# A change to a kernel

A Trainium2 kernel in Tile for eight cores. Each change is traced through the code before it is run; then its result is given, and at the end why.

## The inputs

From the reference program:

~~~python
D_MODEL = 1024
BATCH = 1
SEQ = 1024
DEPTH = 2
CHUNK = 64
LEFT_CHUNKS = 8
BAND = LEFT_CHUNKS + 1
ATTN_HEAD_DIM = 64
ATTN_HEADS = D_MODEL // ATTN_HEAD_DIM
MAX_REL = 256
DN_HEAD_DIM = 128
DN_HEADS = D_MODEL // DN_HEAD_DIM
DN_WIDTH = DN_HEADS * DN_HEAD_DIM
CONV_K = 4
D_FF = 4 * D_MODEL
EPS = 1e-6
N_MIXERS = 2
N_ATTN_LAYERS = (DEPTH + 1) // 2
N_DN_LAYERS = DEPTH // 2
kernel_name = "hybrid_chunk_attn_gated_deltanet_encoder"
_drawn_inputs = setup_float32
def setup_float32(seed: int = 0) -> dict:
    key = jax.random.key(0)
    ks = jax.random.split(key, 18)
    f32 = jnp.float32
    def nrm(k, shape, fan_in, gain=1.0):
        return jax.random.normal(k, shape, f32) * (gain * fan_in ** -0.5)
    def gains(k, shape):
        return 1.0 + 0.02 * jax.random.normal(k, shape, f32)
    NA, NB = N_ATTN_LAYERS, N_DN_LAYERS
    x = jax.random.normal(ks[0], (BATCH, SEQ, D_MODEL), f32)
    attn_norm = gains(ks[1], (NA, D_MODEL))
    attn_w_qkv = nrm(ks[2], (NA, D_MODEL, 3 * D_MODEL), D_MODEL)
    attn_rel_bias = 0.1 * jax.random.normal(ks[3], (NA, ATTN_HEADS, 2 * MAX_REL + 1), f32)
    attn_w_o = nrm(ks[4], (NA, D_MODEL, D_MODEL), D_MODEL)
    dn_norm = gains(ks[5], (NB, D_MODEL))
    dn_w_in = nrm(ks[6], (NB, D_MODEL, 4 * DN_WIDTH + 2 * DN_HEADS), D_MODEL)
    dn_conv_w = nrm(ks[7], (NB, CONV_K, 3 * DN_WIDTH), CONV_K)
    dn_a_log = jnp.log(jax.random.uniform(ks[8], (NB, DN_HEADS), f32, 1.0, 16.0))
    dt = jnp.exp(jax.random.uniform(ks[9], (NB, DN_HEADS), f32,
                                    math.log(1e-3), math.log(1e-1)))
    dn_dt_bias = dt + jnp.log(-jnp.expm1(-dt))
    dn_head_norm = gains(ks[10], (NB, DN_HEAD_DIM))
    dn_w_o = nrm(ks[11], (NB, DN_WIDTH, D_MODEL), DN_WIDTH)
    mlp_norm = gains(ks[12], (DEPTH, D_MODEL))
    mlp_w_up = nrm(ks[13], (DEPTH, D_MODEL, D_FF), D_MODEL)
    mlp_w_down = nrm(ks[14], (DEPTH, D_FF, D_MODEL), D_FF, gain=0.5)
    final_norm = gains(ks[15], (D_MODEL,))
    return {"x": x, "attn_norm": attn_norm, "attn_w_qkv": attn_w_qkv,
            "attn_rel_bias": attn_rel_bias, "attn_w_o": attn_w_o,
            "dn_norm": dn_norm, "dn_w_in": dn_w_in, "dn_conv_w": dn_conv_w,
            "dn_a_log": dn_a_log, "dn_dt_bias": dn_dt_bias, "dn_head_norm": dn_head_norm,
            "dn_w_o": dn_w_o, "mlp_norm": mlp_norm, "mlp_w_up": mlp_w_up,
            "mlp_w_down": mlp_w_down, "final_norm": final_norm}
def setup_float32(seed=0):
    import zlib
    import numpy as np
    out = dict(_drawn_inputs(seed))
    spreads = {}
    factors = {'attn_norm': 8.0,
     'attn_rel_bias': 5.131,
     'dn_norm': 3.475,
     'dn_head_norm': 16.223,
     'mlp_norm': 3.303,
     'final_norm': 8.173}
    for name, (base, spread) in spreads.items():
        noise = np.random.default_rng([zlib.crc32(name.encode()), seed]).standard_normal(out[name].shape)
        drawn = base * np.exp(spread * noise) if base else spread * noise
        out[name] = __import__('jax').numpy.asarray(drawn.astype(out[name].dtype))
    for name, factor in factors.items():
        out[name] = (out[name] * factor).astype(out[name].dtype)
    return out
def setup_inputs():
    return {k: jnp.asarray(v).astype(jnp.bfloat16) for k, v in setup_float32(0).items()}
~~~

## The kernel

This version passes the check below. Parts that the changes do not touch are left out, as marked.

~~~python
import concourse.bass as bass
import concourse.tile as tile
from concourse import mybir
_N = 8
_AX = ("core_a", "core_b", "hbm")
BF = mybir.dt.bfloat16
F16 = mybir.dt.float16
F32 = mybir.dt.float32
AF = mybir.ActivationFunctionType
ALU = mybir.AluOpType
X = mybir.AxisListType.X
NEG = -1.0e30
EPS = 1e-6
def input_shard_spec():
    return {
        "attn_rel_bias": (None, _AX, None),
        "dn_a_log": (None, _AX),
        "dn_dt_bias": (None, _AX),
    }
def kernel(tc, ins, outs):
    nc = tc.nc
    out = outs[0]
    pid = nc.sync.partition_id()
    P = 128
    GROUPS = [list(range(_N))]
# ... lines 26 to 28 left out
    RING = 8
    cpool = tc.alloc_tile_pool(name="const", bufs=1)
    wpool = tc.alloc_tile_pool(name="wring", bufs=RING)
    def ctile(shape, dt, name, bufs=1, tag=None):
        return cpool.tile(shape, dt, name=name, tag=tag or name, bufs=bufs)
    nc.scalar.preload_act_table_set("natural_log_exp_and_others")
    last_dma = [None]
    def wload(kind, layer, c):
        t = wpool.tile([P, 4096], BF, name="wchunk", tag="wchunk")
# ... lines 38 to 55 left out
    identB = ctile([P, P], BF, "identB")
# ... lines 57 to 67 left out
    ap_ = tc.alloc_tile_pool(name="attn", bufs=1)
    def atile(shape, dt, name, bufs=1):
        return ap_.tile(shape, dt, name=name, tag=name, bufs=bufs)
    pa = tc.alloc_tile_pool(name="psA", bufs=1, space=bass.MemoryType.PSUM)
    def pstile(shape, dt, tag, bufs):
        return pa.tile(shape, dt, name=tag, tag=tag, bufs=bufs)
    def warm(ps, rhs, n):
        for _ in range(n):
            nc.tensor.matmul(ps, lhsT=warmB[:, 0:P], rhs=rhs, start=True, stop=True)
# ... lines 77 to 80 left out
    def load_x(t):
        nc.sync.dma_start(out=x_sb[t][:], in_=x_in[t * P:(t + 1) * P, :])
    def load_wq(w):
        nc.sync.dma_start(out=wq_raw[:, w, :, :],
                          in_=wqkv_in[:, bass.ds(pid * P + w * 1024, P)].rearrange("(b p) n -> p b n", p=P))
# ... lines 86 to 91 left out
    def load_bias():
        for h in range(2):
            src = relsb[0:1, h, 129:130]
            src = bass.AP(tensor=src.tensor, offset=src.offset, ap=[list(src.ap[0]), [1, P], [1, 640]])
            nc.sync.dma_start(out=Fb[:, h, :], in_=src)
        nc.gpsimd.memset(Fb[0:64, :, 0:64], NEG)
        nc.gpsimd.memset(Fb[64:128, :, 576:640], NEG)
# ... lines 99 to 119 left out
    wdn = ctile([P, 8, 514], F16, "wdn")
    ab2 = ctile([P, 2], BF, "ab2")
# ... lines 122 to 140 left out
    V = atile([P, 8, P], F16, "V")
# ... lines 142 to 144 left out
    o_all = ctile([P, 1024], BF, "o_all")
    ssq = atile([P, 8], F32, "ssq")
    rs8 = atile([P, 8], F32, "rs8")
    def transpose_tile(t):
        junk = atile([P, 1024], BF, "junk", 2)
        nc.scalar.activation(out=junk[:], in_=x_sb[t][:], func=AF.Square, accum_out=ssq[:, t:t + 1])
        tp = pstile([P, 8, P], BF, "m", 4)
        for b in range(8):
            nc.tensor.transpose(tp[:, b, :], x_sb[t][:, b * P:(b + 1) * P], identB[:])
        nc.vector.tensor_copy(hT[t // 4][:, :, (t % 4) * P:(t % 4 + 1) * P], tp[:])
    def vec_prep():
        vps = pstile([P, 1024], BF, "m", 4)
        nc.tensor.transpose(vps[:, 0:8], rowsA[:], identB[0:8, 0:8])
        nc.vector.tensor_copy(vecA[:], vps[:, 0:8])
        for w in (1, 0, 2):
            (nc.gpsimd if w == 2 else nc.vector).tensor_tensor(
                out=wq[:, w, :, :], in0=wq_raw[:, w, :, :], in1=vecA[:].unsqueeze(2).to_broadcast([P, 8, P]),
                op=ALU.mult)
    def vec_rest():
        vps = pstile([P, 1024], BF, "m", 4)
        nc.tensor.transpose(vps[:, 0:37], rows[0:37, :], identB[0:37, 0:37])
        nc.vector.tensor_copy(vecs[:, 0:37], vps[:, 0:37])
    def stats(i):
        sl = slice(4 * i, 4 * i + 4)
        nc.scalar.activation(out=rs8[:, sl], in_=ssq[:, sl], func=AF.Ln, scale=1.0 / 1024, bias=epsc[:])
        nc.scalar.activation(out=rs8[:, sl], in_=rs8[:, sl], func=AF.Exp, scale=-0.5)
        D = atile([P, 4, P], F32, "D", 2)
        (nc.gpsimd if i else nc.vector).tensor_tensor(out=D[:], in0=identF[:].unsqueeze(1).to_broadcast([P, 4, P]),
                                in1=rs8[:, sl].unsqueeze(2).to_broadcast([P, 4, P]), op=ALU.mult)
        ps = pstile([P, 512], F32, "m", 4)
        nc.tensor.matmul(ps[:], lhsT=onesF[:], rhs=D[:].rearrange("p a b -> p (a b)"), start=True, stop=True)
        rb = atile([P, 512], F32, "rb", 2)
        nc.scalar.copy(rb[:], ps[:])
        return rb
# ... lines 179 to 194 left out
        for hf in range(2):
# ... lines 196 to 205 left out
    def scores(t, h):
        kb0 = max(0, t - 4)
        n = t - kb0 + 1
        S = pstile([P, 1024], F32, "s", 2)
# ... lines 210 to 224 left out
    def flip(t, h, Pm):
        n = t - max(0, t - 4) + 1
        tp = pstile([P, 8, P], F16, "m", 4)
        for i in range(n):
            nc.tensor.transpose(tp[:, i, :], Pm[:, i * P:(i + 1) * P], identH[:])
        PT = atile([P, 5, P], F16, "PT", 3)
        nc.vector.tensor_copy(PT[:, 0:n, :], tp[:, 0:n, :])
        return PT
    ops, o_tok = {}, {}
    def values(t, h, PT, rr):
        kb0 = max(0, t - 4)
        n = t - kb0 + 1
        if h == 0:
            ops[t] = pstile([P, P], F32, "m", 4)
            o_tok[t] = atile([P, P], BF, "o_tok", 2)
        sl = slice(h * 64, h * 64 + 64)
        for i in range(n):
            nc.tensor.matmul(ops[t][:, sl], lhsT=PT[:, i, :], rhs=V[:, kb0 + i, sl], start=(i == 0), stop=(i == n - 1))
        nc.scalar.mul(o_tok[t][:, sl], ops[t][:, sl], rr[:])
    def collect(t):
        tp = pstile([P, P], BF, "m", 4)
        nc.tensor.transpose(tp[:], o_tok[t][:], identB[:])
        nc.vector.tensor_copy(o_all[:, t * P:(t + 1) * P], tp[:])
# ... lines 248 to 293 left out
    def a2a(dst, src):
        with tc.collective(replica_groups=GROUPS, shared_outs=[dst], sems=1) as cc:
            (recv,) = cc.sems
            cc.remote_dma_broadcast_einops(dst, src, remote_sem=recv, rearrange="R p (S t) -> S p R t")
            return cc.wait_inc(recv, 16, acquire=[dst])
    oT = ctile([P, 8, P], BF, "oT")
    a2a(oT[:], o_all[:])
    pb = tc.alloc_tile_pool(name="psB", bufs=8, space=bass.MemoryType.PSUM, reuse_waits="tile")
    def bank(shape=None, dt=F32):
        return pb.tile(shape or [P, 512], dt, name="bk", tag="bk", bufs=8)
    wps = bank()
    warm(wps[:], o_all[:, 512:1024], 8)
    def out_proj(wt, oT_, resT, vm, nm_):
        xnT = ctile([P, 8, P], F32, nm_ + "T")
        xwT = ctile([P, 8, P], BF, nm_ + "w")
        sq = ctile([P, 8, P], BF, nm_ + "sq")
        for g in range(2):
            sl = slice(g * 4, g * 4 + 4)
            ps = bank([P, 4, P])
            for cb in range(4):
                c = g * 4 + cb
                for f in range(8):
                    nc.tensor.matmul(ps[:, cb, :], lhsT=wt[f // 4][:, f % 4, c * P:(c + 1) * P], rhs=oT_[:, f, :],
                                     start=(f == 0), stop=(f == 7))
            nc.vector.tensor_tensor(out=xnT[:, sl, :], in0=ps[:], in1=resT[:, sl, :], op=ALU.add)
            nc.vector.tensor_tensor(out=xwT[:, sl, :], in0=xnT[:, sl, :],
                                    in1=vm[:, sl].unsqueeze(2).to_broadcast([P, 4, P]), op=ALU.mult)
            nc.scalar.square(sq[:, sl, :], xnT[:, sl, :])
        return xnT, xwT, sq
    def mlp_up(layer, xwT, r2=None):
        aT = ctile([P, 32, P], BF, "aT")
        for c in range(8):
            if c >= len(up_t[layer]):
                up_t[layer].append(wload("up", layer, c))
            wt = up_t[layer][c]
            ps = bank([P, 4, P])
            for f in range(4):
                for b in range(8):
                    nc.tensor.matmul(ps[:, f, :], lhsT=wt[:, b, f * P:(f + 1) * P], rhs=xwT[:, b, :],
                                     start=(b == 0), stop=(b == 7))
            r = ctile([P, 4, P], BF, "relu", 3)
            nc.scalar.activation(out=r[:], in_=ps[:], func=AF.Relu)
            r_ = r
            if r2 is not None:
                r_ = ctile([P, 4, P], BF, "relu2", 2)
                nc.gpsimd.tensor_tensor(out=r_[:], in0=r[:], in1=r2[:].unsqueeze(1).to_broadcast([P, 4, P]),
                                        op=ALU.mult)
            nc.vector.tensor_tensor(out=aT[:, c * 4:(c + 1) * 4, :], in0=r[:], in1=r_[:], op=ALU.mult)
        return aT
    x1T, x1w, sq1 = out_proj(wo_t, oT, xT, v_m0, "x1")
    ssp = bank([P, P])
    for b in range(8):
        nc.tensor.matmul(ssp[:], lhsT=onesB[:], rhs=sq1[:, b, :], start=(b == 0), stop=(b == 7))
    r2 = ctile([P, P], F32, "r2")
    nc.vector.tensor_scalar(out=r2[:], in0=ssp[:], scalar1=1.0 / 1024, scalar2=EPS, op0=ALU.mult, op1=ALU.add)
    nc.vector.reciprocal(r2[:], r2[:])
    aT = mlp_up(0, x1w, r2)
    yb = [bank([P, 4, P]) for _ in range(2)]
    dts_ = [wload("down", 0, c) for c in range(8)]
    order = [(c, f, cb) for c in range(6) for f in range(4) for cb in range(8)]
    order += [(c, f, qd * 2 + cb) for qd in range(4) for c in (6, 7) for f in range(4) for cb in range(2)]
    x2T = ctile([P, 8, P], F32, "x2T")
    sq2 = ctile([P, 8, P], BF, "x1sq")
    ssp = bank([P, P])
    def x2_quarter(qd):
        sl = slice(qd * 2, qd * 2 + 2)
        nc.vector.tensor_tensor(out=x2T[:, sl, :], in0=yb[qd // 2][:, (qd % 2) * 2:(qd % 2) * 2 + 2, :],
                                in1=x1T[:, sl, :], op=ALU.add)
        nc.scalar.square(sq2[:, sl, :], x2T[:, sl, :])
    def x2_stat(qd):
        for b in range(2 * qd, 2 * qd + 2):
            nc.tensor.matmul(ssp[:], lhsT=onesB[:], rhs=sq2[:, b, :], start=(b == 0), stop=(b == 7))
    for n_, (c, f, cb) in enumerate(order):
        ff = c * 4 + f
        nc.tensor.matmul(yb[cb // 4][:, cb % 4, :], lhsT=dts_[c][:, f, cb * P:(cb + 1) * P], rhs=aT[:, ff, :],
                         start=(ff == 0 and cb % 4 == 0), stop=(ff == 31), skip_group_check=True)
        if n_ >= 192 and n_ % 16 == 15:
            x2_quarter((n_ - 192) // 16)
            if n_ >= 224:
                x2_stat((n_ - 224) // 16)
    x2_stat(2)
    x2_stat(3)
    rd = ctile([P, P], F32, "rd")
    nc.scalar.activation(out=rd[:], in_=ssp[:], func=AF.Ln, scale=1.0 / 1024, bias=epsc[:])
    nc.scalar.activation(out=rd[:], in_=rd[:], func=AF.Exp, scale=-0.5)
    hown = [ctile([P, 4, P], BF, "hown%d" % g) for g in range(2)]
    for g in range(2):
        sl = slice(g * 4, g * 4 + 4)
        nc.vector.tensor_tensor(out=hown[g][:], in0=x2T[:, sl, :],
                                in1=rd[:].unsqueeze(1).to_broadcast([P, 4, P]), op=ALU.mult)
    dp = tc.alloc_tile_pool(name="dn", bufs=1, reuse_waits="tile")
    def dtile(shape, dt, name, bufs=1):
        return dp.tile(shape, dt, name=name, tag=name, bufs=bufs)
# ... lines 387 to 390 left out
    jgt = dtile([P, P], BF, "jgt")
    nc.gpsimd.tensor_tensor(out=jgt[:], in0=jge[:], in1=identB[:], op=ALU.subtract)
    utF = dtile([P, P], F32, "utF")
    nc.gpsimd.tensor_copy(utF[:], jge[:])
# ... lines 395 to 400 left out
    nc.gpsimd.memset(blk[:, 7, :], 1.0)
    nc.gpsimd.tensor_copy(blk[:, 0, :], identB[:])
    for l in range(1, 7):
        b = 1 << l
# ... lines 405 to 414 left out
    half = dtile([P, 8], F32, "half")
# ... lines 416 to 419 left out
    for w in range(3):
        p_ = dtile([P, 1027], BF, "pr%d" % w)
        nc.gpsimd.memset(p_[:, 0:3], 0.0)
        pr.append(p_)
    hg = [dtile([P, 8, 4, P], BF, "hg%d" % g) for g in range(2)]
    with tc.collective(replica_groups=GROUPS, shared_outs=[t[:] for t in hg], sems=2) as cc:
        for g in range(2):
            cc.remote_dma_broadcast_einops(hg[g][:], hown[g][:], remote_sem=cc.sems[g], repeat="R p b t -> S p R b t")
        for g in range(2):
            agw = cc.wait_inc(cc.sems[g], 16, acquire=[hg[g][:]])
    wps = bank()
    warm(wps[:], hown[0][:].rearrange("p a b -> p (a b)"), 24)
    def wload_late(*a):
        t = wload(*a)
        tc.add_manual_dep(last_dma[0].ins, agw.ins.name,
                          mybir.DependencyInfo(mybir.DependencyClass.Sync, mybir.DependencyReason.DATA),
                          reason="gather first")
        return t
    wo2 = [wload_late("wo2", 0, c) for c in range(2)]
    up_t[1] = [wload_late("up", 1, c) for c in range(RING - 2)]
    zs = ctile([P, 8, P], BF, "zs", tag="x1w")
    ab = dtile([P, 8, 2], F32, "ab")
    def zab(q):
        zps = bank([P, 2, 130])
        for k in range(2):
            for b in range(8):
                nc.tensor.matmul(zps[:, k, :], lhsT=hg[b // 4][:, 2 * q + k, b % 4, :], rhs=wdn[:, b, 384:514],
                                 start=(b == 0), stop=(b == 7))
        nc.vector.tensor_copy(ab[:, 2 * q:2 * q + 2, :], zps[:, :, 128:130])
        nc.scalar.copy(zs[:, 2 * q:2 * q + 2, :], zps[:, :, 0:128])
    for q in range(4):
        zab(q)
    abf = dtile([P, 2], F32, "abf")
    nc.vector.tensor_copy(abf[:], ab2[:])
    nega = dtile([P, 1], F32, "nega")
    nc.scalar.activation(out=nega[:], in_=abf[:, 0:1], func=AF.Exp)
    nc.vector.tensor_scalar(out=nega[:], in0=nega[:], scalar1=-1.0, scalar2=None, op0=ALU.mult)
    av = dtile([P, 8], F32, "av")
    nc.vector.tensor_scalar(out=av[:], in0=ab[:, :, 0], scalar1=abf[:, 1:2], scalar2=None, op0=ALU.add)
    aneg = dtile([P, 8], F32, "aneg")
    nc.vector.scalar_tensor_tensor(out=aneg[:], in0=av[:], scalar=-1.0, in1=av[:], op0=ALU.mult, op1=ALU.min)
    nc.scalar.activation(out=aneg[:], in_=aneg[:], func=AF.Exp)
    nc.scalar.activation(out=aneg[:], in_=aneg[:], func=AF.Ln, bias=1.0)
    nc.vector.scalar_tensor_tensor(out=av[:], in0=av[:], scalar=0.0, in1=aneg[:], op0=ALU.max, op1=ALU.add)
    g = dtile([P, 8], F32, "g")
    nc.vector.tensor_scalar(out=g[:], in0=av[:], scalar1=nega[:], scalar2=None, op0=ALU.mult)
    beta = dtile([P, 8], F32, "beta")
    nc.scalar.activation(out=beta[:], in_=ab[:, :, 1], func=AF.Exp, scale=-1.0)
    nc.vector.tensor_scalar(out=beta[:], in0=beta[:], scalar1=1.0, scalar2=None, op0=ALU.add)
    nc.vector.reciprocal(beta[:], beta[:])
    gcc = dtile([P, 8], F32, "gcc")
    dti = dtile([P, 8, P], BF, "dti")
    egr = dtile([P, 8, P], BF, "egr")
    gl = dtile([P, 8], F32, "gl")
    egc = dtile([P, 8], F32, "egc")
    kdc = dtile([P, 8], F32, "kdc")
    egl = dtile([P, 8], F32, "egl")
    def decay():
        gps = bank([P, 512])
        nc.tensor.matmul(gps[:, 0:8], lhsT=utF[:], rhs=g[:], start=True, stop=True)
        nc.vector.tensor_copy(gcc[:], gps[:, 0:8])
        yield
        for hf in range(2):
            sl = slice(hf * 4, hf * 4 + 4)
            ps = bank([P, 4, P])
            for k in range(4):
                c = hf * 4 + k
                nc.tensor.matmul(ps[:, k, :], lhsT=g[:, c:c + 1].to_broadcast([P, P]), rhs=utF[:], start=True, stop=True)
            nc.vector.tensor_copy(gl[:, sl], ps[:, :, P - 1])
            nc.scalar.activation(out=egr[:, sl, :], in_=ps[:], func=AF.Exp)
            dif = ctile([P, 4, P], F32, "dif", tag="xT")
            for k in range(4):
                c = hf * 4 + k
                nc.vector.scalar_tensor_tensor(out=dif[:, k, :], in0=ps[:, k, :], scalar=gcc[:, c:c + 1], in1=mcap[:],
                                               op0=ALU.subtract, op1=ALU.min)
            nc.scalar.activation(out=dti[:, sl, :], in_=dif[:], func=AF.Exp)
            yield
        nc.scalar.activation(out=egc[:], in_=gcc[:], func=AF.Exp)
        nc.vector.tensor_tensor(out=kdc[:], in0=gl[:], in1=gcc[:], op=ALU.subtract)
        nc.scalar.activation(out=kdc[:], in_=kdc[:], func=AF.Exp)
        nc.scalar.activation(out=egl[:], in_=gl[:], func=AF.Exp)
        yield
    G = 4
    T = 256
    o_dn = ctile([P, 1024], BF, "o_dn", tag="o_all")
    St = [None]
    W2 = [P, 2, P]
    def zgate(q):
        sl = slice(2 * q, 2 * q + 2)
        zt = dtile(W2, BF, "zt", 2)
        nc.scalar.activation(out=zt[:], in_=zs[:, sl, :], func=AF.Tanh, scale=0.5)
        nc.vector.scalar_tensor_tensor(out=zs[:, sl, :], in0=zt[:], scalar=1.0, in1=zs[:, sl, :], op0=ALU.add,
                                       op1=ALU.mult)
    def group(gi):
        ch = slice(2 * gi, 2 * gi + 2)
        s2 = [None] * 3
        sqr = [None] * 3
        for w in (1, 0, 2):
            ps = bank(W2)
            for b in range(8):
                nc.tensor.matmul(ps[:], lhsT=wdn[:, b, w * P:(w + 1) * P], rhs=hg[b // 4][:, ch, b % 4, :], start=(b == 0), stop=(b == 7))
            nc.scalar.copy(pr[w][:, 3 + gi * T:3 + (gi + 1) * T].rearrange("p (a t) -> p a t", a=2), ps[:])
            yield
        for w in (1, 0, 2):
            ps = bank([P, T])
            for j in range(4):
                nc.tensor.matmul(ps[:], lhsT=cdiag[:, w, j, :], rhs=pr[w][:, gi * T + j:gi * T + j + T],
                                 start=(j == 0), stop=(j == 3))
            th = dtile([P, T], BF, "th", 4)
            nc.scalar.activation(out=th[:], in_=ps[:], func=AF.Tanh, scale=0.5)
            s2[w] = dtile([P, T], BF, "s2_%d" % w, 4)
            nc.vector.scalar_tensor_tensor(out=s2[w][:], in0=th[:], scalar=1.0, in1=ps[:], op0=ALU.add, op1=ALU.mult)
            if w < 2:
                sqr[w] = dtile([P, T], BF, "sqr%d" % w, 3)
                nc.scalar.square(sqr[w][:], s2[w][:])
            yield
        qs, ks, vs = s2
        skp = bank([P, 4])
        for w in (1, 0):
            for k in range(2):
                nc.tensor.matmul(skp[:, w * 2 + k:w * 2 + k + 1], lhsT=sqr[w][:, k * P:(k + 1) * P],
                                 rhs=onesB[:, 0:1], start=True, stop=True)
        skh = dtile([P, 4], F32, "skh", 2)
        nc.vector.tensor_scalar(out=skh[:], in0=skp[:], scalar1=4 * EPS, scalar2=None, op0=ALU.add)
        r2c = dtile([P, 4], F32, "r2c", 2)
        nc.vector.reciprocal(r2c[:], skh[:])
        sc = dtile([P, 2], F32, "sc", 4)
        nc.vector.tensor_tensor(out=sc[:], in0=beta[:, ch], in1=r2c[:, 2:4], op=ALU.mult)
        nsc = dtile([P, 2], F32, "nsc", 4)
        nc.vector.tensor_scalar(out=nsc[:], in0=sc[:], scalar1=-1.0, scalar2=None, op0=ALU.mult)
        srt = dtile([P, 4], F32, "srt", 4)
        nc.gpsimd.tensor_tensor(out=srt[:], in0=skh[:], in1=half[:, 0:4], op=ALU.pow)
        vsc = dtile([P, 2], F32, "vsc", 4)
        nc.vector.tensor_scalar(out=vsc[:], in0=srt[:, 2:4], scalar1=0.5, scalar2=None, op0=ALU.mult)
        fq = dtile([P, 2], F32, "fq", 4)
        nc.vector.scalar_tensor_tensor(out=fq[:], in0=srt[:, 0:2], scalar=DNS, in1=r2c[:, 0:2], op0=ALU.mult,
                                       op1=ALU.mult)
        ps = bank([P, 2, 2, P])
        for k in range(2):
            ksl = slice(k * P, (k + 1) * P)
            nc.tensor.matmul(ps[:, 0, k, :], lhsT=ks[:, ksl], rhs=ks[:, ksl], start=True, stop=True)
            nc.tensor.matmul(ps[:, 1, k, :], lhsT=ks[:, ksl], rhs=qs[:, ksl], start=True, stop=True)
        NT = dtile(W2, BF, "NT", 4)
        for k in range(2):
            nc.vector.scalar_tensor_tensor(out=NT[:, k, :], in0=ps[:, 0, k, :], scalar=sc[:, k:k + 1],
                                           in1=dti[:, 2 * gi + k, :], op0=ALU.mult, op1=ALU.mult)
        mt = dtile(W2, BF, "mt", 4)
        nc.vector.tensor_tensor(out=mt[:], in0=NT[:], in1=lm[:, 0, :].unsqueeze(1).to_broadcast(W2), op=ALU.mult)
        Y = dtile(W2, BF, "Y", 4)
        nc.vector.tensor_tensor(out=Y[:], in0=identB[:].unsqueeze(1).to_broadcast(W2), in1=mt[:], op=ALU.subtract)
        cts = []
        for l in range(1, 7):
            ct = dtile(W2, BF, "ct", 18)
            nc.gpsimd.tensor_tensor(out=ct[:], in0=NT[:], in1=lm[:, l, :].unsqueeze(1).to_broadcast(W2), op=ALU.mult)
            cts.append(ct)
        qkT = dtile(W2, BF, "qkT", 4)
        nc.vector.tensor_tensor(out=qkT[:], in0=ps[:, 1, :, :], in1=dti[:, ch, :], op=ALU.mult)
        yield
        ps = bank(W2, BF)
        for k in range(2):
            nc.tensor.transpose(ps[:, k, :], Y[:, k, :], identB[:])
        Xm = dtile(W2, BF, "X", 4)
        nc.vector.tensor_copy(Xm[:], ps[:])
        ps = bank([P, 4, P], BF)
        for k in range(2):
            nc.tensor.transpose(ps[:, k, :], vs[:, k * P:(k + 1) * P], identB[:])
            nc.tensor.transpose(ps[:, 2 + k, :], ks[:, k * P:(k + 1) * P], identB[:])
        rhs = dtile([P, 2, 2 * P], BF, "rhs", 4)
        kd = dtile(W2, BF, "kd", 4)
        for k in range(2):
            c = 2 * gi + k
            nc.scalar.mul(rhs[:, k, 0:P], ps[:, k, :], vsc[:, k:k + 1])
            nc.scalar.mul(rhs[:, k, P:2 * P], ps[:, 2 + k, :], egc[:, c:c + 1])
            nc.scalar.mul(kd[:, k, :], ps[:, 2 + k, :], kdc[:, c:c + 1])
        qeg = dtile(W2, BF, "qeg", 4)
        nc.gpsimd.tensor_tensor(out=qeg[:], in0=qs[:].rearrange("p (c t) -> p c t", c=2), in1=egr[:, ch, :],
                                op=ALU.mult)
        eglI = dtile(W2, BF, "eglI", 4)
        nc.gpsimd.tensor_tensor(out=eglI[:], in0=identB[:].unsqueeze(1).to_broadcast(W2),
                                in1=egl[:, ch].unsqueeze(2).to_broadcast(W2), op=ALU.mult)
        yield
        zgate(gi)
        yield
        for l in range(1, 7):
            b = 1 << l
            ct = cts[l - 1]
            ps = bank(W2)
            for k in range(2):
                nc.tensor.matmul(ps[:, k, :], lhsT=ct[:, k, :], rhs=Xm[:, k, :], start=True, stop=True)
            T1 = dtile(W2, BF, "T1", 6)
            nc.scalar.copy(T1[:], ps[:])
            yield
            ps = bank([P, 2, 2, 64])
            Xv = Xm[:].rearrange("p c (n two b) -> p (c n) two b", two=2, b=b)
            Yv = Y[:].rearrange("p c (n two b) -> p (c n) two b", two=2, b=b)
# ... lines 615 to 624 left out
                                        in1=ps[:, 0, :, :].rearrange("p c (n b) -> p (c n) b", b=b), op=ALU.subtract)
            nc.vector.tensor_tensor(out=Yv[:, :, 1, :], in0=Yv[:, :, 1, :],
                                    in1=ps[:, 1, :, :].rearrange("p c (n b) -> p (c n) b", b=b), op=ALU.subtract)
            yield
        ps = bank([P, 2, 2 * P])
        for k in range(2):
            nc.tensor.matmul(ps[:, k, :], lhsT=Y[:, k, :], rhs=rhs[:, k, :], start=True, stop=True)
        uw = dtile([P, 2, 2 * P], BF, "uw", 4)
        for k in range(2):
            nc.scalar.mul(uw[:, k, P:2 * P], ps[:, k, P:2 * P], nsc[:, k:k + 1])
            nc.vector.tensor_scalar(out=uw[:, k, 0:P], in0=ps[:, k, 0:P], scalar1=sc[:, k:k + 1], scalar2=None,
                                    op0=ALU.mult)
        yield
        ps = bank([P, 2, 2, P])
        for k in range(2):
            nc.tensor.matmul(ps[:, 0, k, :], lhsT=identB[:], rhs=eglI[:, k, :], start=True, stop=False)
            nc.tensor.matmul(ps[:, 0, k, :], lhsT=uw[:, k, P:2 * P], rhs=kd[:, k, :], start=False, stop=True)
        for k in range(2):
            nc.tensor.matmul(ps[:, 1, k, :], lhsT=identB[:], rhs=qeg[:, k, :], start=True, stop=False)
            nc.tensor.matmul(ps[:, 1, k, :], lhsT=uw[:, k, P:2 * P], rhs=qkT[:, k, :], start=False, stop=True)
        AQ = dtile([P, 2, 2, P], BF, "AQ", 4)
        nc.vector.tensor_copy(AQ[:, 0], ps[:, 0])
        nc.scalar.copy(AQ[:, 1], ps[:, 1])
        yield
        ob = bank(W2)
        for k in range(2):
            c = 2 * gi + k
            S0 = St[-1]
            if c < 7:
                ps = bank([P, P])
                nc.tensor.matmul(ps[:], lhsT=kd[:, k, :], rhs=uw[:, k, 0:P], start=True, stop=(c == 0))
                if c > 0:
                    nc.tensor.matmul(ps[:], lhsT=AQ[:, 0, k, :], rhs=S0[:], start=False, stop=True)
                S = dtile([P, P], BF, "St", 4)
                nc.vector.tensor_copy(S[:], ps[:])
                St.append(S)
            nc.tensor.matmul(ob[:, k, :], lhsT=qkT[:, k, :], rhs=uw[:, k, 0:P], start=True, stop=(c == 0))
            if c > 0:
                nc.tensor.matmul(ob[:, k, :], lhsT=AQ[:, 1, k, :], rhs=S0[:], start=False, stop=True)
        so = dtile([P, 2], F32, "so", 2)
        for k in range(2):
            jk = dtile([P, P], BF, "jk", 2)
            nc.scalar.activation(out=jk[:], in_=ob[:, k, :], func=AF.Square, accum_out=so[:, k:k + 1])
        yield
        nc.vector.tensor_tensor(out=so[:], in0=so[:], in1=fq[:], op=ALU.mult)
        nc.vector.tensor_tensor(out=so[:], in0=so[:], in1=fq[:], op=ALU.mult)
        nc.vector.tensor_scalar(out=so[:], in0=so[:], scalar1=1.0 / 128, scalar2=EPS, op0=ALU.mult, op1=ALU.add)
        nc.gpsimd.tensor_tensor(out=so[:], in0=so[:], in1=mhalf[:, 0:2], op=ALU.pow)
        fo = dtile([P, 2], F32, "fo", 2)
        nc.vector.scalar_tensor_tensor(out=fo[:], in0=so[:], scalar=0.5, in1=fq[:], op0=ALU.mult, op1=ALU.mult)
        yield
        ps = bank(W2, BF)
        for k in range(2):
            og = dtile([P, P], BF, "og", 3)
            nc.vector.scalar_tensor_tensor(out=og[:], in0=ob[:, k, :], scalar=fo[:, k:k + 1],
                                           in1=zs[:, 2 * gi + k, :], op0=ALU.mult, op1=ALU.mult)
            nc.tensor.transpose(ps[:, k, :], og[:], identB[:])
        nc.scalar.mul(o_dn[:, gi * T:(gi + 1) * T].rearrange("p (c t) -> p c t", c=2), ps[:], v_hn)
    live = [decay()]
    step = 0
    while step == 0 or live or step < SKEW * G:
        if step % SKEW == 0 and step // SKEW < G:
            live.insert(0, group(step // SKEW))
        live = [it for it in live if next(it, 0) is None]
        step += 1
    oT2 = ctile([P, 8, P], BF, "oT")
    a2a(oT2[:], o_dn[:])
    wps = bank()
    warm(wps[:], o_dn[:, 512:1024], 8)
    nc.scalar.preload_act_table_set("natural_log_exp_and_others")
    dp.release()
    x3T, x3w, sq3 = out_proj(wo2, oT2, x2T, v_m1, "x1")
    ssp = bank([P, 1])
    for b in range(8):
        nc.tensor.matmul(ssp[:], lhsT=sq3[:, b, :], rhs=onesB[:, 0:1], start=(b == 0), stop=(b == 7))
    rc = ctile([P, 1], F32, "rc")
    nc.vector.tensor_scalar(out=rc[:], in0=ssp[:], scalar1=1.0 / 1024, scalar2=EPS, op0=ALU.mult, op1=ALU.add)
    nc.vector.reciprocal(rc[:], rc[:])
    x3 = ctile([P, 1024], F32, "x3", tag="xT")
    for g_ in range(2):
        ps = bank([P, 512])
        for cb in range(4):
            nc.tensor.transpose(ps[:, cb * P:(cb + 1) * P], x3T[:, g_ * 4 + cb, :], identF[:])
        nc.vector.tensor_copy(x3[:, g_ * 512:(g_ + 1) * 512], ps[:])
    aT = mlp_up(1, x3w)
    yb = [bank([P, 512]) for _ in range(2)]
    for c in range(8):
        wt = wload("down", 1, c)
# ... lines 713 to 718 left out
    for g_ in range(2):
        sl = slice(g_ * 512, (g_ + 1) * 512)
        nc.vector.scalar_tensor_tensor(out=x3[:, sl], in0=yb[g_][:], scalar=rc[:], in1=x3[:, sl], op0=ALU.mult,
                                       op1=ALU.add)
        jk = ctile([P, 512], BF, "relu", 3)
        nc.scalar.activation(out=jk[:], in_=x3[:, sl], func=AF.Square, accum_out=s4[:, g_:g_ + 1])
    r4 = ctile([P, 1], F32, "r4")
    nc.vector.tensor_tensor(out=r4[:], in0=s4[:, 0:1], in1=s4[:, 1:2], op=ALU.add)
    nc.scalar.activation(out=r4[:], in_=r4[:], func=AF.Ln, scale=1.0 / 1024, bias=epsc[:])
    nc.scalar.activation(out=r4[:], in_=r4[:], func=AF.Exp, scale=-0.5)
    yo = ctile([P, 1024], BF, "yo", tag="x_own")
    fp = tc.alloc_tile_pool(name="fin", bufs=1)
    every = [fp.tile([P, 8, 512], BF, name="every%d" % i) for i in range(2)]
    for g_ in range(2):
        sl = slice(g_ * 512, (g_ + 1) * 512)
        nc.vector.scalar_tensor_tensor(out=yo[:, sl], in0=x3[:, sl], scalar=r4[:], in1=wf[:, sl], op0=ALU.mult,
                                       op1=ALU.mult)
    with tc.collective(replica_groups=GROUPS, shared_outs=[e[:] for e in every], sems=2) as cc:
        for g_ in range(2):
            cc.remote_dma_broadcast_einops(every[g_][:], yo[:, g_ * 512:(g_ + 1) * 512], remote_sem=cc.sems[g_],
# ... lines 739 to 745 left out
    wpool.release()
    cpool.release()
DNS = 128.0 ** -0.5
SKEW = 6
~~~

## The check

Each version is built for the chip and then run in the instruction-level simulator with its race detector on. The run must end, and the outputs must be finite and agree with the reference within bounds. A version can fail by a data race, a semaphore race, a deadlock, NaN or inf, wrong values, a read of memory that it has not written, or a refusal by the build. The simulator fills memory that was never written with NaN and refuses most reads of bytes that still belong to an earlier tile. Tile gives a tile its slot at its first write; tiles of one tag take their slots in the order in which the code first writes them, while other ready work may be reordered; a deadlock over slots is found when the kernel is built.

## Change 1, to the kernel above

~~~diff
--- before.py
+++ after.py
@@ -439,34 +439,12 @@
     up_t[1] = [wload_late("up", 1, c) for c in range(RING - 2)]
     zs = ctile([P, 8, P], BF, "zs", tag="x1w")
     ab = dtile([P, 8, 2], F32, "ab")
-    def zab(q):
-        zps = bank([P, 2, 130])
-        for k in range(2):
-            for b in range(8):
-                nc.tensor.matmul(zps[:, k, :], lhsT=hg[b // 4][:, 2 * q + k, b % 4, :], rhs=wdn[:, b, 384:514],
-                                 start=(b == 0), stop=(b == 7))
-        nc.vector.tensor_copy(ab[:, 2 * q:2 * q + 2, :], zps[:, :, 128:130])
-        nc.scalar.copy(zs[:, 2 * q:2 * q + 2, :], zps[:, :, 0:128])
-    for q in range(4):
-        zab(q)
     abf = dtile([P, 2], F32, "abf")
-    nc.vector.tensor_copy(abf[:], ab2[:])
     nega = dtile([P, 1], F32, "nega")
-    nc.scalar.activation(out=nega[:], in_=abf[:, 0:1], func=AF.Exp)
-    nc.vector.tensor_scalar(out=nega[:], in0=nega[:], scalar1=-1.0, scalar2=None, op0=ALU.mult)
     av = dtile([P, 8], F32, "av")
-    nc.vector.tensor_scalar(out=av[:], in0=ab[:, :, 0], scalar1=abf[:, 1:2], scalar2=None, op0=ALU.add)
     aneg = dtile([P, 8], F32, "aneg")
-    nc.vector.scalar_tensor_tensor(out=aneg[:], in0=av[:], scalar=-1.0, in1=av[:], op0=ALU.mult, op1=ALU.min)
-    nc.scalar.activation(out=aneg[:], in_=aneg[:], func=AF.Exp)
-    nc.scalar.activation(out=aneg[:], in_=aneg[:], func=AF.Ln, bias=1.0)
-    nc.vector.scalar_tensor_tensor(out=av[:], in0=av[:], scalar=0.0, in1=aneg[:], op0=ALU.max, op1=ALU.add)
     g = dtile([P, 8], F32, "g")
-    nc.vector.tensor_scalar(out=g[:], in0=av[:], scalar1=nega[:], scalar2=None, op0=ALU.mult)
     beta = dtile([P, 8], F32, "beta")
-    nc.scalar.activation(out=beta[:], in_=ab[:, :, 1], func=AF.Exp, scale=-1.0)
-    nc.vector.tensor_scalar(out=beta[:], in0=beta[:], scalar1=1.0, scalar2=None, op0=ALU.add)
-    nc.vector.reciprocal(beta[:], beta[:])
     gcc = dtile([P, 8], F32, "gcc")
     dti = dtile([P, 8, P], BF, "dti")
     egr = dtile([P, 8, P], BF, "egr")
@@ -474,53 +452,80 @@
     egc = dtile([P, 8], F32, "egc")
     kdc = dtile([P, 8], F32, "kdc")
     egl = dtile([P, 8], F32, "egl")
+    nc.vector.tensor_copy(abf[:], ab2[:])
+    nc.scalar.activation(out=nega[:], in_=abf[:, 0:1], func=AF.Exp)
+    nc.vector.tensor_scalar(out=nega[:], in0=nega[:], scalar1=-1.0, scalar2=None, op0=ALU.mult)
+    G = 4
+    T = 256
+    o_dn = ctile([P, 1024], BF, "o_dn", tag="o_all")
+    St = [None]
+    W2 = [P, 2, P]
     def decay():
+        aps = bank([P, 8, 2])
+        for R in range(8):
+            for b in range(8):
+                nc.tensor.matmul(aps[:, R, :], lhsT=hg[b // 4][:, R, b % 4, :], rhs=wdn[:, b, 512:514],
+                                 start=(b == 0), stop=(b == 7))
+        nc.vector.tensor_copy(ab[:], aps[:])
+        yield 1.2
+        nc.vector.tensor_scalar(out=av[:], in0=ab[:, :, 0], scalar1=abf[:, 1:2], scalar2=None, op0=ALU.add)
+        nc.vector.scalar_tensor_tensor(out=aneg[:], in0=av[:], scalar=-1.0, in1=av[:], op0=ALU.mult, op1=ALU.min)
+        nc.scalar.activation(out=aneg[:], in_=aneg[:], func=AF.Exp)
+        nc.scalar.activation(out=aneg[:], in_=aneg[:], func=AF.Ln, bias=1.0)
+        nc.scalar.activation(out=beta[:], in_=ab[:, :, 1], func=AF.Exp, scale=-1.0)
+        nc.vector.scalar_tensor_tensor(out=av[:], in0=av[:], scalar=0.0, in1=aneg[:], op0=ALU.max, op1=ALU.add)
+        nc.vector.tensor_scalar(out=g[:], in0=av[:], scalar1=nega[:], scalar2=None, op0=ALU.mult)
+        nc.vector.tensor_scalar(out=beta[:], in0=beta[:], scalar1=1.0, scalar2=None, op0=ALU.add)
+        nc.vector.reciprocal(beta[:], beta[:])
+        yield 1.8
         gps = bank([P, 512])
         nc.tensor.matmul(gps[:, 0:8], lhsT=utF[:], rhs=g[:], start=True, stop=True)
         nc.vector.tensor_copy(gcc[:], gps[:, 0:8])
-        yield
+        nc.scalar.activation(out=egc[:], in_=gcc[:], func=AF.Exp)
+        yield 0.5
         for hf in range(2):
             sl = slice(hf * 4, hf * 4 + 4)
             ps = bank([P, 4, P])
             for k in range(4):
                 c = hf * 4 + k
                 nc.tensor.matmul(ps[:, k, :], lhsT=g[:, c:c + 1].to_broadcast([P, P]), rhs=utF[:], start=True, stop=True)
-            nc.vector.tensor_copy(gl[:, sl], ps[:, :, P - 1])
-            nc.scalar.activation(out=egr[:, sl, :], in_=ps[:], func=AF.Exp)
             dif = ctile([P, 4, P], F32, "dif", tag="xT")
             for k in range(4):
                 c = hf * 4 + k
                 nc.vector.scalar_tensor_tensor(out=dif[:, k, :], in0=ps[:, k, :], scalar=gcc[:, c:c + 1], in1=mcap[:],
                                                op0=ALU.subtract, op1=ALU.min)
+            nc.vector.tensor_copy(gl[:, sl], ps[:, :, P - 1])
+            nc.scalar.activation(out=egr[:, sl, :], in_=ps[:], func=AF.Exp)
+            yield 0.9
             nc.scalar.activation(out=dti[:, sl, :], in_=dif[:], func=AF.Exp)
-            yield
-        nc.scalar.activation(out=egc[:], in_=gcc[:], func=AF.Exp)
+            yield 0.6 if hf == 0 else 0.2
         nc.vector.tensor_tensor(out=kdc[:], in0=gl[:], in1=gcc[:], op=ALU.subtract)
         nc.scalar.activation(out=kdc[:], in_=kdc[:], func=AF.Exp)
         nc.scalar.activation(out=egl[:], in_=gl[:], func=AF.Exp)
-        yield
-    G = 4
-    T = 256
-    o_dn = ctile([P, 1024], BF, "o_dn", tag="o_all")
-    St = [None]
-    W2 = [P, 2, P]
     def zgate(q):
         sl = slice(2 * q, 2 * q + 2)
+        zps = bank(W2)
+        for k in range(2):
+            for b in range(8):
+                nc.tensor.matmul(zps[:, k, :], lhsT=hg[b // 4][:, 2 * q + k, b % 4, :], rhs=wdn[:, b, 384:512],
+                                 start=(b == 0), stop=(b == 7))
+            if k == 0:
+                yield 0.6
+        yield 0.6
         zt = dtile(W2, BF, "zt", 2)
-        nc.scalar.activation(out=zt[:], in_=zs[:, sl, :], func=AF.Tanh, scale=0.5)
-        nc.vector.scalar_tensor_tensor(out=zs[:, sl, :], in0=zt[:], scalar=1.0, in1=zs[:, sl, :], op0=ALU.add,
-                                       op1=ALU.mult)
+        nc.scalar.activation(out=zt[:], in_=zps[:], func=AF.Tanh, scale=0.5)
+        nc.vector.scalar_tensor_tensor(out=zs[:, sl, :], in0=zt[:], scalar=1.0, in1=zps[:], op0=ALU.add, op1=ALU.mult)
     def group(gi):
         ch = slice(2 * gi, 2 * gi + 2)
         s2 = [None] * 3
         sqr = [None] * 3
-        for w in (1, 0, 2):
+        def proj(w):
             ps = bank(W2)
             for b in range(8):
-                nc.tensor.matmul(ps[:], lhsT=wdn[:, b, w * P:(w + 1) * P], rhs=hg[b // 4][:, ch, b % 4, :], start=(b == 0), stop=(b == 7))
+                nc.tensor.matmul(ps[:], lhsT=wdn[:, b, w * P:(w + 1) * P], rhs=hg[b // 4][:, ch, b % 4, :],
+                                 start=(b == 0), stop=(b == 7))
             nc.scalar.copy(pr[w][:, 3 + gi * T:3 + (gi + 1) * T].rearrange("p (a t) -> p a t", a=2), ps[:])
-            yield
-        for w in (1, 0, 2):
+        def conv(w):
             ps = bank([P, T])
             for j in range(4):
                 nc.tensor.matmul(ps[:], lhsT=cdiag[:, w, j, :], rhs=pr[w][:, gi * T + j:gi * T + j + T],
@@ -532,7 +537,18 @@
             if w < 2:
                 sqr[w] = dtile([P, T], BF, "sqr%d" % w, 3)
                 nc.scalar.square(sqr[w][:], s2[w][:])
-            yield
+        proj(1)
+        yield PT
+        proj(0)
+        yield PT
+        conv(1)
+        yield PT * 0.5
+        proj(2)
+        yield PT
+        conv(0)
+        yield PT * 0.5
+        conv(2)
+        yield 0.7
         qs, ks, vs = s2
         skp = bank([P, 4])
         for w in (1, 0):
@@ -541,29 +557,24 @@
                                  rhs=onesB[:, 0:1], start=True, stop=True)
         skh = dtile([P, 4], F32, "skh", 2)
         nc.vector.tensor_scalar(out=skh[:], in0=skp[:], scalar1=4 * EPS, scalar2=None, op0=ALU.add)
+        srt = dtile([P, 4], F32, "srt", 4)
+        nc.gpsimd.tensor_tensor(out=srt[:], in0=skh[:], in1=half[:, 0:4], op=ALU.pow)
+        ps = bank([P, 2, 2, P])
+        for k in range(2):
+            ksl = slice(k * P, (k + 1) * P)
+            nc.tensor.matmul(ps[:, 0, k, :], lhsT=ks[:, ksl], rhs=ks[:, ksl], start=True, stop=True)
+            nc.tensor.matmul(ps[:, 1, k, :], lhsT=ks[:, ksl], rhs=qs[:, ksl], start=True, stop=True)
         r2c = dtile([P, 4], F32, "r2c", 2)
         nc.vector.reciprocal(r2c[:], skh[:])
         sc = dtile([P, 2], F32, "sc", 4)
         nc.vector.tensor_tensor(out=sc[:], in0=beta[:, ch], in1=r2c[:, 2:4], op=ALU.mult)
-        nsc = dtile([P, 2], F32, "nsc", 4)
-        nc.vector.tensor_scalar(out=nsc[:], in0=sc[:], scalar1=-1.0, scalar2=None, op0=ALU.mult)
-        srt = dtile([P, 4], F32, "srt", 4)
-        nc.gpsimd.tensor_tensor(out=srt[:], in0=skh[:], in1=half[:, 0:4], op=ALU.pow)
-        vsc = dtile([P, 2], F32, "vsc", 4)
-        nc.vector.tensor_scalar(out=vsc[:], in0=srt[:, 2:4], scalar1=0.5, scalar2=None, op0=ALU.mult)
-        fq = dtile([P, 2], F32, "fq", 4)
-        nc.vector.scalar_tensor_tensor(out=fq[:], in0=srt[:, 0:2], scalar=DNS, in1=r2c[:, 0:2], op0=ALU.mult,
-                                       op1=ALU.mult)
-        ps = bank([P, 2, 2, P])
-        for k in range(2):
-            ksl = slice(k * P, (k + 1) * P)
-            nc.tensor.matmul(ps[:, 0, k, :], lhsT=ks[:, ksl], rhs=ks[:, ksl], start=True, stop=True)
-            nc.tensor.matmul(ps[:, 1, k, :], lhsT=ks[:, ksl], rhs=qs[:, ksl], start=True, stop=True)
         NT = dtile(W2, BF, "NT", 4)
         for k in range(2):
             nc.vector.scalar_tensor_tensor(out=NT[:, k, :], in0=ps[:, 0, k, :], scalar=sc[:, k:k + 1],
                                            in1=dti[:, 2 * gi + k, :], op0=ALU.mult, op1=ALU.mult)
-        mt = dtile(W2, BF, "mt", 4)
+        qkT = dtile(W2, BF, "qkT", 4)
+        nc.vector.tensor_tensor(out=qkT[:], in0=ps[:, 1, :, :], in1=dti[:, ch, :], op=ALU.mult)
+        mt = dtile(W2, BF, "mt", 2)
         nc.vector.tensor_tensor(out=mt[:], in0=NT[:], in1=lm[:, 0, :].unsqueeze(1).to_broadcast(W2), op=ALU.mult)
         Y = dtile(W2, BF, "Y", 4)
         nc.vector.tensor_tensor(out=Y[:], in0=identB[:].unsqueeze(1).to_broadcast(W2), in1=mt[:], op=ALU.subtract)
@@ -572,34 +583,23 @@
             ct = dtile(W2, BF, "ct", 18)
             nc.gpsimd.tensor_tensor(out=ct[:], in0=NT[:], in1=lm[:, l, :].unsqueeze(1).to_broadcast(W2), op=ALU.mult)
             cts.append(ct)
-        qkT = dtile(W2, BF, "qkT", 4)
-        nc.vector.tensor_tensor(out=qkT[:], in0=ps[:, 1, :, :], in1=dti[:, ch, :], op=ALU.mult)
-        yield
+        yield 2.4
         ps = bank(W2, BF)
         for k in range(2):
             nc.tensor.transpose(ps[:, k, :], Y[:, k, :], identB[:])
         Xm = dtile(W2, BF, "X", 4)
         nc.vector.tensor_copy(Xm[:], ps[:])
-        ps = bank([P, 4, P], BF)
-        for k in range(2):
-            nc.tensor.transpose(ps[:, k, :], vs[:, k * P:(k + 1) * P], identB[:])
-            nc.tensor.transpose(ps[:, 2 + k, :], ks[:, k * P:(k + 1) * P], identB[:])
+        nsc = dtile([P, 2], F32, "nsc", 4)
+        nc.vector.tensor_scalar(out=nsc[:], in0=sc[:], scalar1=-1.0, scalar2=None, op0=ALU.mult)
+        vsc = dtile([P, 2], F32, "vsc", 4)
+        nc.vector.tensor_scalar(out=vsc[:], in0=srt[:, 2:4], scalar1=0.5, scalar2=None, op0=ALU.mult)
+        fq = dtile([P, 2], F32, "fq", 4)
+        nc.vector.scalar_tensor_tensor(out=fq[:], in0=srt[:, 0:2], scalar=DNS, in1=r2c[:, 0:2], op0=ALU.mult,
+                                       op1=ALU.mult)
+        yield 0.7
         rhs = dtile([P, 2, 2 * P], BF, "rhs", 4)
         kd = dtile(W2, BF, "kd", 4)
-        for k in range(2):
-            c = 2 * gi + k
-            nc.scalar.mul(rhs[:, k, 0:P], ps[:, k, :], vsc[:, k:k + 1])
-            nc.scalar.mul(rhs[:, k, P:2 * P], ps[:, 2 + k, :], egc[:, c:c + 1])
-            nc.scalar.mul(kd[:, k, :], ps[:, 2 + k, :], kdc[:, c:c + 1])
-        qeg = dtile(W2, BF, "qeg", 4)
-        nc.gpsimd.tensor_tensor(out=qeg[:], in0=qs[:].rearrange("p (c t) -> p c t", c=2), in1=egr[:, ch, :],
-                                op=ALU.mult)
-        eglI = dtile(W2, BF, "eglI", 4)
-        nc.gpsimd.tensor_tensor(out=eglI[:], in0=identB[:].unsqueeze(1).to_broadcast(W2),
-                                in1=egl[:, ch].unsqueeze(2).to_broadcast(W2), op=ALU.mult)
-        yield
-        zgate(gi)
-        yield
+        tk = [None]
         for l in range(1, 7):
             b = 1 << l
             ct = cts[l - 1]
@@ -608,7 +608,25 @@
                 nc.tensor.matmul(ps[:, k, :], lhsT=ct[:, k, :], rhs=Xm[:, k, :], start=True, stop=True)
             T1 = dtile(W2, BF, "T1", 6)
             nc.scalar.copy(T1[:], ps[:])
-            yield
+            if l == 1:
+                tk[0] = bank([P, 4, P], BF)
+                for k in range(2):
+                    nc.tensor.transpose(tk[0][:, k, :], vs[:, k * P:(k + 1) * P], identB[:])
+                    nc.tensor.transpose(tk[0][:, 2 + k, :], ks[:, k * P:(k + 1) * P], identB[:])
+            if l in (1, 2):
+                k = l - 1
+                c = 2 * gi + k
+                nc.scalar.mul(rhs[:, k, 0:P], tk[0][:, k, :], vsc[:, k:k + 1])
+                nc.scalar.mul(rhs[:, k, P:2 * P], tk[0][:, 2 + k, :], egc[:, c:c + 1])
+                nc.scalar.mul(kd[:, k, :], tk[0][:, 2 + k, :], kdc[:, c:c + 1])
+            if l == 2:
+                qeg = dtile(W2, BF, "qeg", 4)
+                nc.gpsimd.tensor_tensor(out=qeg[:], in0=qs[:].rearrange("p (c t) -> p c t", c=2), in1=egr[:, ch, :],
+                                        op=ALU.mult)
+                eglI = dtile(W2, BF, "eglI", 4)
+                nc.gpsimd.tensor_tensor(out=eglI[:], in0=identB[:].unsqueeze(1).to_broadcast(W2),
+                                        in1=egl[:, ch].unsqueeze(2).to_broadcast(W2), op=ALU.mult)
+            yield 0.75
             ps = bank([P, 2, 2, 64])
             Xv = Xm[:].rearrange("p c (n two b) -> p (c n) two b", two=2, b=b)
             Yv = Y[:].rearrange("p c (n two b) -> p (c n) two b", two=2, b=b)
@@ -625,7 +643,7 @@
                                         in1=ps[:, 0, :, :].rearrange("p c (n b) -> p (c n) b", b=b), op=ALU.subtract)
             nc.vector.tensor_tensor(out=Yv[:, :, 1, :], in0=Yv[:, :, 1, :],
                                     in1=ps[:, 1, :, :].rearrange("p c (n b) -> p (c n) b", b=b), op=ALU.subtract)
-            yield
+            yield 0.85
         ps = bank([P, 2, 2 * P])
         for k in range(2):
             nc.tensor.matmul(ps[:, k, :], lhsT=Y[:, k, :], rhs=rhs[:, k, :], start=True, stop=True)
@@ -634,7 +652,7 @@
             nc.scalar.mul(uw[:, k, P:2 * P], ps[:, k, P:2 * P], nsc[:, k:k + 1])
             nc.vector.tensor_scalar(out=uw[:, k, 0:P], in0=ps[:, k, 0:P], scalar1=sc[:, k:k + 1], scalar2=None,
                                     op0=ALU.mult)
-        yield
+        yield 1.1
         ps = bank([P, 2, 2, P])
         for k in range(2):
             nc.tensor.matmul(ps[:, 0, k, :], lhsT=identB[:], rhs=eglI[:, k, :], start=True, stop=False)
@@ -645,7 +663,7 @@
         AQ = dtile([P, 2, 2, P], BF, "AQ", 4)
         nc.vector.tensor_copy(AQ[:, 0], ps[:, 0])
         nc.scalar.copy(AQ[:, 1], ps[:, 1])
-        yield
+        yield 1.2
         ob = bank(W2)
         for k in range(2):
             c = 2 * gi + k
@@ -661,18 +679,21 @@
             nc.tensor.matmul(ob[:, k, :], lhsT=qkT[:, k, :], rhs=uw[:, k, 0:P], start=True, stop=(c == 0))
             if c > 0:
                 nc.tensor.matmul(ob[:, k, :], lhsT=AQ[:, 1, k, :], rhs=S0[:], start=False, stop=True)
+            if k == 0:
+                yield 0.6
+        yield 0.4
         so = dtile([P, 2], F32, "so", 2)
         for k in range(2):
             jk = dtile([P, P], BF, "jk", 2)
             nc.scalar.activation(out=jk[:], in_=ob[:, k, :], func=AF.Square, accum_out=so[:, k:k + 1])
-        yield
+        yield 0.6
         nc.vector.tensor_tensor(out=so[:], in0=so[:], in1=fq[:], op=ALU.mult)
         nc.vector.tensor_tensor(out=so[:], in0=so[:], in1=fq[:], op=ALU.mult)
         nc.vector.tensor_scalar(out=so[:], in0=so[:], scalar1=1.0 / 128, scalar2=EPS, op0=ALU.mult, op1=ALU.add)
         nc.gpsimd.tensor_tensor(out=so[:], in0=so[:], in1=mhalf[:, 0:2], op=ALU.pow)
+        yield 2.0
         fo = dtile([P, 2], F32, "fo", 2)
         nc.vector.scalar_tensor_tensor(out=fo[:], in0=so[:], scalar=0.5, in1=fq[:], op0=ALU.mult, op1=ALU.mult)
-        yield
         ps = bank(W2, BF)
         for k in range(2):
             og = dtile([P, P], BF, "og", 3)
@@ -680,13 +701,18 @@
                                            in1=zs[:, 2 * gi + k, :], op0=ALU.mult, op1=ALU.mult)
             nc.tensor.transpose(ps[:, k, :], og[:], identB[:])
         nc.scalar.mul(o_dn[:, gi * T:(gi + 1) * T].rearrange("p (c t) -> p c t", c=2), ps[:], v_hn)
-    live = [decay()]
-    step = 0
-    while step == 0 or live or step < SKEW * G:
-        if step % SKEW == 0 and step // SKEW < G:
-            live.insert(0, group(step // SKEW))
-        live = [it for it in live if next(it, 0) is None]
-        step += 1
+    PT = 1.15
+    queue = [(0.0, 0, decay())]
+    queue += [(1.0 + 6.1 * i, 1 + i, group(i)) for i in range(G)]
+    queue += [(22.0 + 5.0 * i, 5 + i, zgate(i)) for i in range(G)]
+    ENG = mybir.EngineType
+    with tc.manual_schedule(engines={ENG.PE, ENG.Activation, ENG.DVE, ENG.Pool}):
+        while queue:
+            queue.sort(key=lambda e: e[:2])
+            t_, n_, gen_ = queue.pop(0)
+            dt_ = next(gen_, None)
+            if dt_ is not None:
+                queue.append((t_ + dt_, n_, gen_))
     oT2 = ctile([P, 8, P], BF, "oT")
     a2a(oT2[:], o_dn[:])
     wps = bank()
@@ -746,4 +772,3 @@
     wpool.release()
     cpool.release()
 DNS = 128.0 ** -0.5
-SKEW = 6
~~~

### Trace

1. Hunks in order.
 - Hunk 1: removes `zab` and its four calls. The declarations of `abf`, `nega`, `av`, `aneg`, `g`, `beta` stay, without their arithmetic.
 - Hunk 2: `abf`/`nega` arithmetic moves below the declarations, and `G`, `T`, `o_dn`, `St`, `W2` move up. `decay` gains `aps = bank([P, 8, 2])` and the `av`/`g`/`beta` chain, with `egc` earlier and timed yields. `zgate` becomes a generator with its own `zps` bank. Projections become `proj(w)`.
 - Hunk 3: explicit order of `proj`/`conv` with delays.
 - Hunks 4 and 5: `srt` and the `ks`/`qs` products move up, `qkT` moves up, `nsc`, `vsc`, `fq` move one segment later, `mt` goes from 4 buffers to 2.
 - Hunk 6: the token transposes become `tk[0]`, written at l=1 and read at l=1 and 2. `qeg` and `eglI` move to l=2.
 - Later hunks: delays, a yield between the two `ob` chunks, `fo` merged with the `og` segment.
 - Driver: a time-sorted queue inside `tc.manual_schedule` over PE, Activation, DVE and Pool. `SKEW` is removed.

2. Emission order of `decay`. The delays 1.2, 1.8, 0.5, 0.9, 0.6, 0.9, 0.2 put its segments at 0, 1.2, 3.0, 3.5, 4.4, 5.0, 5.9 and 6.1. `beta` and `g` are written at 1.2, `gcc` and `egc` at 3.0, `dti` 0–3 at 4.4, `dti` 4–7 at 5.9, `kdc` and `egl` at 6.1.
 Group 0 starts at 1.0, with `PT = 1.15`: proj(1) 1.0, proj(0) 2.15, conv(1) 3.3, proj(2) 3.875, conv(0) 5.025, conv(2) 5.6, score segment 6.3. Does that segment read `beta` or `dti` before they are emitted? It runs at 6.3, after 6.1, so every decay product precedes it. Groups 1 to 3 are 6.1, 12.2 and 18.3 later.

3. Rest of group 0: `Xm`, `nsc`, `vsc`, `fq` at 8.7; l=1 at 9.4; each l costs 0.75 + 0.85 = 1.6; `uw` at 19.0; `AQ` at 20.1; `ob` chunk 0 at 21.3, chunk 1 at 21.9; `so` at 22.3; pow at 22.9; `og` at 24.9.
 Does `og` read `zs` before `zgate` writes it? `zgate(0)` starts at 22.0 and writes `zs[:, sl, :]` at 23.2. For i=1, 28.2 against 31.0; for i=2, 33.2 against 37.1; for i=3, 38.2 against 43.2. All eight chunks are written first, under the same name.

4. State chain. `S0 = St[-1]` is now evaluated on both sides of `yield 0.6`. Chunks run at 21.3, 21.9, 27.4, 28.0, 33.5, 34.1, 39.6, 40.2. No other group appends between, so chunk c sees the S of chunk c-1; c=0 takes None and its guarded matmul is skipped. The `St` tag has four buffers, and each S dies in the following chunk.

5. Convolution history: conv(w) of group gi reads columns gi*256 to gi*256+258 of `pr[w]`. The first three come from the previous group (or the memset), emitted 6.1 earlier; the rest from proj(w). conv(1) follows proj(1), conv(0) follows proj(0), conv(2) follows proj(2).

6. `decay`'s new projection. `hg[b // 4][:, R, b % 4, :]` against `wdn[:, b, 512:514]` gives [P, 2] per R; the width of `wdn` is 514, and the old code read the same columns as 128:130 of 384:514. `ab[:]` is [P, 8, 2], matching `aps`. Eight accumulations share one bank but run one after another; the Trainium skill's PSUM page says a starting matmul clears the written-bits and not the data, so finished columns survive. The same closes `zps`: its k=0 sum has stopped before the yield, and `ob` k=0 likewise.

7. Operand legality in `zgate`. ScalarE reads `zps`; the VectorE `scalar_tensor_tensor` takes `zt` from SBUF and `zps` from PSUM, a single PSUM input, which the PSUM page permits. Pool still touches only SBUF, `skh`, `half`, `mhalf`, `NT`, `lm`, `qs`, `egr`, `identB`, `egl` and `so` among it. Taking z from fp32 PSUM skips a bf16 rounding, so values move only slightly.

8. Moved reads. `vsc` is written at 8.7 and read at 9.4. `rhs` and `kd` get k=0 at l=1 and k=1 at l=2; the first reader of `rhs` is at 19.0 and of `kd` at 20.1. `qeg` and `eglI` are written at l=2 and read at 20.1. `tk[0] = bank(...)` does not rebind `ps`, and `T1` already holds its copy; the new code assigns k and c, not the b used by the rearranges. Lines 615 to 624 are left out; they sit after these.

9. SBUF slots under a fixed order. Tags with four buffers and one tile per group are never reused. `r2c` (2) now lives until 8.7, or 2.4, against a period of 6.1. `mt` (2) dies in its own segment. `sqr` (3) dies at the score segment. `ct` (18): group 3 writes its six at 24.6, while group 0's last l is at 17.4, so six slots are free. `so` lives 2.6 with two buffers. `dif` (tag `xT`, one buffer): the hf=0 tile is read at 4.4 and the hf=1 tile written at 5.0. No request precedes its release in emission order.

10. PSUM slots, where a fixed engine order could hang. Banks held across yields: `ob` for 3.6, `zps` for 1.2, `tk[0]` for 1.6, each at most one at a time given spacings of 6.1, 5.0 and 6.1. With `skp`, `ps` or a pair in the current segment, about five of eight are in use. Would strict rotation strand `ob`, since more than eight banks are requested between 21.3 and 24.9? Slots are handed out from a free pool, not by rotation, so a free bank exists and each wait points to earlier work in one common order; that order has no cycle.

11. Names. `PT` at kernel level is set before any generator runs; `flip` and `values` bind their own. `g` is still the tile when `decay` runs. Bare ends of generators give None from `next(gen_, None)` and drop out; no yield gives None. `SKEW` has no remaining printed use.

12. Bank sharing and order across engines. `decay` reads one `ps` with VectorE, then ScalarE; `AQ` does so with both. Tile serialises two engines on a bank within one tensor, and no wait was hand-written in the removed blocks. `o_dn` (tag `o_all`) is first written at 24.9, long after the `warm` that reads `o_all`; `zs` likewise takes the `x1w` slot after `mlp_up(0, x1w, r2)`.

13. Weighing: no fault was found. The riskiest new access is the long-held `ob` bank under a fixed PE order, closed by the count of at most about five live banks among `bufs=8`; next is `og`'s read of `zs`, closed by 23.2 before 24.9. What remains is the unseen behaviour of `manual_schedule`. The forecast is a pass.

Verdict before the run: it passes the check (chance of passing: 80 in 100).

### Result

The version passed the check.

## Why change 1 passed

A near version read memory that it had not written, or went out of bounds:

~~~text
concourse.bass_interp.WorkerFailure: Worker process crashed during simulation: 1 (exit code 1), 2 (exit code 1), 3 (exit code 1), 4 (exit code 1), 5 (exit code 1), 6 (exit code 1), 7 (exit code 1), 8 (exit code 1)
Worker 1 raised RuntimeError: Attempt to read data for sbuf tensor zs_1717 (id: 230) accessed memory that's potentially conflicting with
- x1w_912 (line 33, id: 174)
(The other workers' errors are in this exception's `raised`, and on stderr.)
~~~

From that version to this one:

~~~diff
--- before.py
+++ after.py
@@ -705,5 +705,5 @@
     queue = [(0.0, 0, decay())]
     queue += [(1.0 + 6.1 * i, 1 + i, group(i)) for i in range(G)]
-    queue += [(24.5 + 3.0 * i, 5 + i, zgate(i)) for i in range(G)]
+    queue += [(22.0 + 5.0 * i, 5 + i, zgate(i)) for i in range(G)]
     ENG = mybir.EngineType
     with tc.manual_schedule(engines={ENG.PE, ENG.Activation, ENG.DVE, ENG.Pool}):
~~~

The place where it could most easily break is the read of `zs[:, 2 * gi + k, :]` in the `og` segment. Each `zs` slice now has one writer, the last line of `zgate(q)`, and only the driver's queue times place that writer ahead of the reader.

Adding up the yields puts `og` at 24.9, 31.0, 37.1 and 43.2. With `22.0 + 5.0 * i` and two yields of 0.6, `zgate` writes at 23.2, 28.2, 33.2 and 38.2, so every write is emitted before its read.

The near version differs only in `24.5 + 3.0 * i`. Its writes fall at 25.7, 28.7, 31.7 and 34.7. Group 0 reads at 24.9, ahead of 25.7; the other three are in order.

`zs` is declared with `tag="x1w"`, so bytes not yet written as `zs` still belong to `x1w`. The message names that pair: a read of `zs_1717` conflicting with `x1w_912`.

The deciding rule comes from the check and the message: most reads of bytes that still belong to an earlier tile are refused, this one included. From the code, a read emitted before its write has no write to depend on. Likely the chip would have returned old `x1w` bytes (not run).

The trace in hindsight. Step 3 decided it: it asked whether `og` reads `zs` before `zgate` writes it, and its pairs 23.2/24.9, 28.2/31.0, 33.2/37.1 and 38.2/43.2 all recount. Step 13 put the `ob` bank ahead of this read as the riskiest access; the near run shows that the `zs` order is the one that breaks. Step 8 sets the left-out lines 615 to 624 aside. Step 10 rests on slots coming from a free pool under `manual_schedule`, whose behaviour is not printed. The pass settles both doubts for the build and the simulator only.

To carry over. When a change turns a producer and its consumer into separately timed generators, add up the yields for every index and check that each write is emitted before its read, above all where the tile shares a tag with an earlier one.
